# A change to a kernel

A Trainium2 kernel in raw Bass. Each change is traced through the code before it is run; then its result is given, and at the end why.

## The inputs

From the reference program:

~~~python
D_MODEL = 1024
BATCH = 1
SEQ = 512
DEPTH = 1
DEC_BATCH = 8
DEC_SEQ = 1
PAST_LEN = 4096
PAGE_SIZE = 128
D_CONV = D_MODEL
D_POOL = D_MODEL // 2
N_POOL_GROUPS = 4
POOL_GROUP = D_POOL // N_POOL_GROUPS
POOL_OUT_GROUP = D_MODEL // N_POOL_GROUPS
POOL_WINDOWS = (2, 4, 8, 16)
POOL_STATE = max(POOL_WINDOWS) - 1
CONV_WIDTH = 3
D_FF = ((8 * D_MODEL // 3 + 127) // 128) * 128
ALPHA = (2.0 * DEPTH) ** 0.25
BETA = (8.0 * DEPTH) ** -0.25
LN_EPS = 1e-5
SPLITS = [D_CONV, 2 * D_CONV, 3 * D_CONV, 3 * D_CONV + D_POOL, 3 * D_CONV + D_POOL + D_MODEL]
D_IN = 3 * D_CONV + D_POOL + 2 * D_MODEL
kernel_name = "gated_conv_pool_macaron_deepnorm_step"
_drawn_inputs = setup_inputs
def setup_inputs(seed: int = 0) -> dict:
    key = jax.random.key(seed)
    ks = jax.random.split(key, 24)
    f32 = jnp.float32
    nrm = lambda k, shape, s: jax.random.normal(k, shape, f32) * s
    L = DEPTH
    return {
        "x_prompt": nrm(ks[0], (BATCH, SEQ, D_MODEL), 1.0),
        "x_sample": nrm(ks[1], (DEC_BATCH, DEC_SEQ, D_MODEL), 1.0),
        "state_conv": nrm(ks[2], (L, DEC_BATCH, CONV_WIDTH - 1, D_CONV), 1.0),
        "state_pool": nrm(ks[3], (L, DEC_BATCH, POOL_STATE, D_POOL), 1.0),
        "ln1_g": 1.0 + nrm(ks[4], (L, D_MODEL), 0.02),
        "ln1_b": nrm(ks[5], (L, D_MODEL), 0.02),
        "ffn1_wg": nrm(ks[6], (L, D_MODEL, D_FF), D_MODEL ** -0.5),
        "ffn1_wu": nrm(ks[7], (L, D_MODEL, D_FF), D_MODEL ** -0.5),
        "ffn1_wd": nrm(ks[8], (L, D_FF, D_MODEL), BETA * D_FF ** -0.5),
        "w_in": nrm(ks[9], (L, D_MODEL, D_IN), D_MODEL ** -0.5),
        "conv_w": nrm(ks[10], (L, CONV_WIDTH, D_CONV), CONV_WIDTH ** -0.5),
        "pool_w": nrm(ks[11], (L, N_POOL_GROUPS, POOL_GROUP, POOL_OUT_GROUP), POOL_GROUP ** -0.5),
        "pool_scale": 1.0 + nrm(ks[12], (L, D_MODEL), 0.02),
        "w_out": nrm(ks[13], (L, D_MODEL, D_MODEL), BETA * D_MODEL ** -0.5),
        "ln2_g": 1.0 + nrm(ks[14], (L, D_MODEL), 0.02),
        "ln2_b": nrm(ks[15], (L, D_MODEL), 0.02),
        "ffn2_wg": nrm(ks[16], (L, D_MODEL, D_FF), D_MODEL ** -0.5),
        "ffn2_wu": nrm(ks[17], (L, D_MODEL, D_FF), D_MODEL ** -0.5),
        "ffn2_wd": nrm(ks[18], (L, D_FF, D_MODEL), BETA * D_FF ** -0.5),
        "ln3_g": 1.0 + nrm(ks[19], (L, D_MODEL), 0.02),
        "ln3_b": nrm(ks[20], (L, D_MODEL), 0.02),
    }
def setup_inputs(seed=0):
    import zlib
    import numpy as np
    out = dict(_drawn_inputs(seed))
    spreads = {}
    factors = {'pool_scale': 8.0, 'ln2_g': 2.842, 'ln2_b': 2.844, 'ln3_g': 2.834, 'ln3_b': 2.948}
    for name, (base, spread) in spreads.items():
        noise = np.random.default_rng([zlib.crc32(name.encode()), seed]).standard_normal(out[name].shape)
        drawn = base * np.exp(spread * noise) if base else spread * noise
        out[name] = __import__('jax').numpy.asarray(drawn.astype(out[name].dtype))
    for name, factor in factors.items():
        out[name] = (out[name] * factor).astype(out[name].dtype)
    return out
~~~

## The kernel

This version passes the check below. Parts that the changes do not touch are left out, as marked.

~~~python
from contextlib import ExitStack
import concourse.bass as bass
from concourse import mybir
ALU = mybir.AluOpType
ACT = mybir.ActivationFunctionType
AX_X = mybir.AxisListType.X
F32 = mybir.dt.float32
F32R = mybir.dt.float32r
P = 128
LN_EPS = 1e-5
POOL_WINDOWS = (2, 4, 8, 16)
BLOCKS = 8
# ... lines 13 to 16 left out
    def on(self, ins):
        ins.then_inc(self.sem, 1)
        self.n += 1
        return self.n
def build(nc, x_prompt, x_sample, state_conv, state_pool, ln1_g, ln1_b, ffn1_wg, ffn1_wu, ffn1_wd,
# ... lines 22 to 29 left out
    ALPHA = (2.0 * depth) ** 0.25
    N = T + NS
    H = N // 2
    HB = T - H
    K = D // P
    HK = K // 2
    KF = FF // P
    G = len(POOL_WINDOWS)
    TT = T // P
    assert K == BLOCKS and KF == 22 and K == 2 * G and N % 4 == 0 and H <= 512
    GROUPS = (8, 6, 8)
    GROUP_AT = [sum(GROUPS[:g]) for g in range(len(GROUPS))]
    LAST_GROUP = len(GROUPS) - 1
    assert sum(GROUPS) == KF and LAST_GROUP == 2 and max(GROUPS[:-1]) == 2 * HK and not any(g % 2 for g in GROUPS)
    UNITS = [None]
# ... lines 45 to 49 left out
    NU = len(UNITS) - 1
    LAST_UP = KF - 1
    assert NU % 2 == 0 and UNITS[NU] == ("up", LAST_UP)
    DOWN_PAIR = (3, 0, 1, 3)
    CLOSING = [4, 4, 4]
    EARLY = [K - c for c in CLOSING]
# ... lines 56 to 64 left out
    with ExitStack() as ctx:
        def sb(name, shape, dt=F32):
            return ctx.enter_context(nc.sbuf_tensor(name, shape, dt))
        def sem(name):
            return ctx.enter_context(nc.semaphore(name))
        def phase(*tensors):
            with ExitStack() as over:
                return [over.enter_context(nc.sbuf_tensor(name, shape, dt)) for name, shape, dt in tensors]
        x32 = sb("x32", [P, K, N])
        xh = sb("xh", [P, K, N], F32R)
        [xl] = phase(("xl", [P, K, N], F32R))
        xl32 = sb("xl32", [P, K, N])
# ... lines 77 to 97 left out
        first_p, first_u, first_q = (temps[:, i * H:(i + 1) * H] for i in (4, 5, 6))
        first_uq = temps[:, 5 * H:7 * H]
# ... lines 100 to 103 left out
        wh_slot = wh[:].rearrange("p (s k) n -> p s (k n)", k=HK)
        wl_slot = wl[:].rearrange("p (s k) n -> p s (k n)", k=HK)
        raw_slot = raw[:].rearrange("p (s k) n -> p s (k n)", k=HK)
# ... lines 107 to 113 left out
        _, form32, _, mid32, even32 = phase(
            ("form_gap", [P, 4, HK * H], F32), ("form32", [P, 4, HK * H], F32),
            ("mid_gap", [P, MID_LO_AT - HID_AT], F32), ("mid32", [P, 3, HK, H], F32), ("even32", [P, 2, H], F32))
# ... lines 117 to 146 left out
        _, pext, psmp, win, q32, qh, ql, csb, uext, usmp, first, sampsum = phase(
            ("mix_gap", [P, HID_AT + TAILS], F32), ("pext", [P, WP], F32),
            ("psmp", [P, NS, 16], F32), ("win", [P, 2, WP], F32), ("q32", [P, N], F32),
            ("qh", [P, N], F32R), ("ql", [P, N], F32R), ("csb", [P, N], F32), ("uext", [P, 2 + T], F32),
            ("usmp", [P, NS, 3], F32), ("first", [P, 16], F32), ("sampsum", [P, NS], F32))
        assert WP + 16 * NS + 2 * WP + 4 * N + 2 + T + 4 * NS + 16 <= HID_LO_AT - HID_AT - TAILS
        _, ymix, vmix, sga, sgp, yp = phase(
            ("mix_gap2", [P, HID_LO_AT + EARLY_HID], F32), ("ymix", [P, N], F32), ("vmix", [P, N], F32),
            ("sga", [P, N], F32), ("sgp", [P, N], F32), ("yp", [P, 2, N], F32))
        assert 6 * N <= OPENED
        yrow, ysrow = phase(("yrow", [P, TT, D], F32), ("ysrow", [NS, D], F32))
        ps = ctx.enter_context(nc.psum_tensor("ps", [P, 8, 512], F32))
        def bank(pair, h):
            return ps[:, 2 * pair + h, 0:H]
        def pair_of(pair):
            return ps[:, 2 * pair:2 * pair + 2, 0:H]
        def two(ap):
            return ap.rearrange("p (h n) -> p h n", h=2)
        def half(ap, h):
            return ap[:, h * H:(h + 1) * H]
# ... lines 167 to 175 left out
        def group_of(f):
            return max(g for g in range(len(GROUPS)) if GROUP_AT[g] <= f)
# ... lines 178 to 187 left out
        x_ready = sem("x_ready")
# ... lines 189 to 192 left out
        lo_ready = sem("lo_ready")
        t13_made = sem("t13_made")
        t2_made = sem("t2_made")
        t4_made = sem("t4_made")
        t13_round = sem("t13_round")
        t24_round = sem("t24_round")
        t13_ready = sem("t13_ready")
# ... lines 200 to 203 left out
        w_used = sem("w_used")
        kept = sem("kept")
        p_taken = sem("p_taken")
        q_taken = sem("q_taken")
        u_taken = sem("u_taken")
# ... lines 209 to 243 left out
        ffn = [Ffn(1), Ffn(2)]
        norm = [Norm(1), Norm(2), Norm(3)]
        pads_made = sem("pads_made")
        p_link = sem("p_link")
        q_made = sem("q_made")
        q_round = sem("q_round")
        q_ready = sem("q_ready")
        c_copied = sem("c_copied")
        u_made = sem("u_made")
        ya_made = sem("ya_made")
        sga_made = sem("sga_made")
        sgp_made = sem("sgp_made")
        yp_copied = sem("yp_copied")
        a_gated = sem("a_gated")
        p_gated = sem("p_gated")
# ... lines 259 to 262 left out
        tails_copied = sem("tails_copied")
        tails_out = sem("tails_out")
# ... lines 265 to 270 stand in the diff
        for n in range(2):
            for j in range(4):
                counted(n, "open", j)
            for p in range(1, NU + 1):
# ... lines 275 to 284 left out
                counted(n, "P7", p)
            counted(n, "Q4", NU)
# ... lines 287 to 293 stand in the diff
        SET = ({"B11": 0, "B21": 1, "B22": 2, "T1": 3, "T3": 4, "T2": 5, "T4": 6},
               {"T4": 7, "B11": 8, "B21": 9, "B22": 10, "T1": 11, "T3": 12, "T2": 13})
        FOR = {"B11": "P1", "B21": "P2", "B22": "Q3", "T1": "Q5", "T3": "P7", "T2": "P6", "T4": "Q4"}
        RING, FIRST, MIXED, SECOND, LAST = ((wh, wl, raw), (first_hi, first_lo, first_raw), (mixed_hi, mixed_lo, mixed_raw),
                                            (second_hi, second_lo, second_raw), (last_hi, last_lo, last_raw))
        area, slot, lands, free, landed, hi_no, lo_no = {}, {}, {}, {}, {}, {}, {}
# ... lines 300 to 306 left out
        def place(what, at, size, product, loaded=True):
# ... lines 308 to 330 left out
        def unit_no(n, p):
            return NU * n + p
        def unit_place(n, p):
            for name, at in SET[p % 2].items():
                place((n, name, p), at, 1, (n, FOR[name], p), name[0] == "B")
            halves[0] += 1
            hi_no[n, p] = halves[0]
# ... lines 338 to 346 stand in the diff
            for p in range(1, NU + 1):
                unit_place(n, p)
            for d in range(K):
                chunk_place((n, "down", d), DOWN_AT[d], 2)
# ... lines 351 to 362 left out
        def block_of(what, k):
            hi, lo, _ = area[what]
            return hi[:, slot[what] * HK + k, :], lo[:, slot[what] * HK + k, :]
        def kblocks(p):
            return HK if UNITS[p][0] == "up" else GROUPS[UNITS[p][1]] // 2
        def slots(ap, at, p):
            return ap[:, at, 0:kblocks(p) * P]
        def thirteen(ap, n, p):
            return slots(ap, slice(slot[n, "T1", p], slot[n, "T1", p] + 2), p)
# ... lines 372 to 377 stand in the diff
                MID_NO[f] = len(MID_NO) + 1
        MIDS = [MID_NO[GROUP_AT[g] + GROUPS[g] - 1] for g in range(LAST_GROUP)]
# ... lines 380 to 390 left out
        def _(sp):
# ... lines 392 to 400 left out
            def load_unit(n, p):
                if UNITS[p][0] == "up":
                    f = UNITS[p][1]
                    b11, b21 = column(wg_v[n], f)[:, 0:HK, :], column(wg_v[n], f)[:, HK:K, :]
                    b12_, b22 = column(wu_v[n], f)[:, 0:HK, :], column(wu_v[n], f)[:, HK:K, :]
                else:
                    _, g, j = UNITS[p]
                    k0, k1 = GROUP_AT[g], GROUP_AT[g] + GROUPS[g]
                    b11, b21 = (column(wd_v[n], 2 * j)[:, k0 + i:k1:2, :] for i in range(2))
                    b12_, b22 = (column(wd_v[n], 2 * j + 1)[:, k0 + i:k1:2, :] for i in range(2))
# ... lines 411 to 544 left out
        def _(act):
            def copy(out, in_):
                return nc.scalar.activation(out, in_, ACT.Copy)
# ... lines 548 to 550 left out
            def round_unit(n, p):
                for name in ("B11", "B22", "B21"):
                    act.wait_ge(land[slot[n, name, p]], landed[n, name, p])
                s = slice(slot[n, "B11", p], slot[n, "B11", p] + 3)
# ... lines 555 to 561 stand in the diff
            def round_form(n, i):
                act.wait_ge(form_made, 4 * n + i + 1)
# ... lines 564 to 595 left out
            def ffn_steps(n):
# ... lines 597 to 600 left out
                def hid_up(f, pair):
                    act.wait_ge(s.hid_made, f + 1)
                    if f == 0:
                        act.wait_ge(w_used, number[n, "open", 3])
# ... lines 605 to 611 stand in the diff
                        copy(one_hi[:, one_at(f), :], bank(pair, 0))
                        ins = copy(rest_hi, bank(pair, 1))
# ... lines 614 to 616 left out
                def round_mid(f):
                    if f not in MID_NO:
                        return
                    act.wait_ge(s.mid_made, MID_NO[f])
                    i = (f - GROUP_AT[group_of(f)]) // 2
# ... lines 622 to 628 stand in the diff
                    x_bank = bank((p + 1) % 2, 1)
                    nc.scalar.activation(x_bank, x_bank, ACT.Silu).then_inc(s.on2, 1)
                def unit_steps(p):
                    was = UNITS[p - 1] or ("open", 1)
                    no = unit_no(n, p)
                    x_bank, z_bank = bank((p + 1) % 2, 1), bank(2, (p + 1) % 2)
                    down = UNITS[p][0] == "down"
# ... lines 636 to 658 stand in the diff
                        round_twenty_four(n, p + 1)
                    if was[0] != "down":
                        round_mid(was[1])
# ... lines 662 to 701 left out
            def norm_steps(n, last=False):
                s = norm[n]
                first = EARLY[n]
                def square_halves(h, tiles):
                    for i in tiles:
                        square_tile(n, first + CLOSING[n] * h + i, first + i, h)
                square_halves(0, range(CLOSING[n]))
                nc.scalar.activation(warm[:], ones_mean[:, 0:1], ACT.Sqrt)
                for h in range(2):
                    act.wait_ge(s.chain, 8 * h + 4)
                    nc.scalar.activation(root[:], variance[:], ACT.Sqrt).then_inc(s.rooted, 1)
                    if h == 0:
                        square_halves(1, BETWEEN[n].get("offset", ()))
                    elif last:
                        row_copies_of(0)
                    act.wait_ge(s.spread, 2 * h + 1)
                    copy(offset[:], bank(1, h)).then_inc(s.offset, 1)
                    if last and h == 1:
                        row_copies_of(1)
                    for kk in range(K // 2):
                        if h == 0 and kk + 1 < K // 2:
                            square_halves(1, BETWEEN[n].get(kk + 1, ()))
                        act.wait_ge(s.scaled, 4 * h + kk + 1)
                        for k in (2 * kk, 2 * kk + 1):
                            b = par[:, (2 * n + 1) * K + k:(2 * n + 1) * K + k + 1]
                            v = half(x32[:, k, :], h)
                            ins = nc.scalar.activation(v, v, ACT.Identity, bias=b)
                        ins.then_inc(s.biased, 1)
                        if not last:
                            act.wait_ge(s.biased, 4 * h + kk + 1)
                            copy(pair_tiles(xh, kk, h), pair_tiles(x32, kk, h)).then_inc(s.round, 1)
                    if h == 0:
                        square_halves(1, BETWEEN[n].get(K // 2, ()))
                if not last:
                    nc.scalar.activation(warm[:], ones_mean[:, 0:1], ACT.Sigmoid if n == 0 else ACT.Silu)
# ... lines 737 to 740 left out
            def reused(used, times):
                if times:
                    act.wait_ge(used, times)
            def mix_group(g):
                def next_chunk(j):
                    c = g * 12 + j + 6
                    round_chunk(("mix", c) if c < 12 * G else ("out", c - 12 * G))
                def copy_c(j, at):
                    act.wait_ge(w_used, number["mix", g * 12 + at])
                    reused(u_made, g * 2 + j)
                    copy(two(csb[:]), pair_of(1 if j == 0 else 0)).then_inc(c_copied, 1)
# ... lines 752 to 765 stand in the diff
                copy_c(0, 1)
# ... lines 767 to 779 stand in the diff
                gates(1, 10)
            for g in range(G):
# ... lines 782 to 810 left out
        def _(dve):
            tt, ts, stt = nc.vector.tensor_tensor, nc.vector.tensor_scalar, nc.vector.scalar_tensor_tensor
# ... lines 813 to 830 left out
            for k in range(K):
                dve.wait_ge(x_read[k % 2], k // 2 + 1)
                tt(xl[:, k, :], x32[:, k, :], xh[:, k, :].bitcast(F32), ALU.subtract).then_inc(x_ready, 1)
            dve.wait_ge(cols_made, K + 2)
            read.on(copy(par[:], ps[:, 7, 0:10 * K]))
# ... lines 836 to 862 stand in the diff
                tt(twenty_four(wl_slot, n, p), twenty_four(raw_slot, n, p), twenty_four(wh_slot, n, p).bitcast(F32),
                   ALU.subtract).then_inc(t24_ready, 1)
            def form_sums(n):
                done = 4 * n
# ... lines 867 to 869 left out
                dve.wait_ge(form_made, done + 2)
                tt(form(form32, 2), form(form32, 1), quarter(x32, 0, 1), ALU.add).then_inc(form_made, 1)
                tt(form(form32, 3), quarter(x32, 0, 0), quarter(x32, 1, 0), ALU.subtract).then_inc(form_made, 1)
                dve.wait_ge(form_made, done + 4)
# ... lines 874 to 880 stand in the diff
                    dve.wait_ge(s.gate_on, f + 1)
                    dve.wait_ge(w_used, number[n, "open", 2 * f + 1])
                    tt(pair_of(2 * f + 1), two(gate[f]), pair_of(2 * f + 1), ALU.mult).then_inc(s.hid_made, 1)
                def hid_rest(f, pair):
                    dve.wait_ge(s.hid_round, f + 1)
                    i = (f - GROUP_AT[group_of(f)]) // 2
                    def rest(lo, whole, hi):
                        return tt(lo, whole, hi.bitcast(F32), ALU.subtract)
                    if f % 2 == 0 and (group_of(f) < LAST_GROUP or f == GROUP_AT[-1]):
                        ins = rest(one_lo[:, one_at(f), :], bank(pair, 0), one_hi[:, one_at(f), :])
                        if f == GROUP_AT[-1]:
                            ins = rest(rest_lo, bank(pair, 1), rest_hi)
                    elif group_of(f) < LAST_GROUP:
                        ins = rest(two_lo[:, :, i, :], pair_of(pair), two_hi[:, :, i, :])
                    else:
                        i = f - GROUP_AT[-1] - 1
# ... lines 897 to 916 stand in the diff
                    dve.wait_ge(s.mid_round, MID_NO[f])
# ... lines 918 to 925 stand in the diff
                    dve.wait_ge(kept, 3 * unit_no(n, p) - 2)
                    tt(gate_sum, first_p, bank((p + 1) % 2, 0), ALU.add).then_inc(p_taken, 1)
                def up_first(p):
                    dve.wait_ge(w_used, number[n, "Q3", p])
# ... lines 930 to 935 left out
                def hid_pair(p):
                    f = UNITS[p][1]
                    dve.wait_ge(s.on1, f - 1)
                    dve.wait_ge(s.on2, f - 1)
                    dve.wait_ge(u_taken, unit_no(n, p))
# ... lines 941 to 972 stand in the diff
                        up_second(p - 1)
# ... lines 974 to 1006 stand in the diff
                    rest_thirteen(n, 1)
                    rest_twenty_four(n, 1)
                    dve.wait_ge(norm[1].biased, 8)
# ... lines 1010 to 1015 stand in the diff
                form_rest(n, 1)
                if n == 0:
                    rest_twenty_four(n, 1)
                form_rest(n, 2)
# ... lines 1020 to 1051 stand in the diff
                    dve.wait_ge(s.centred, m + 1)
                    if n_added:
                        dve.wait_ge(s.c_sum, n_added)
                    tt(part(tile_sum), part(tile_sum) if n_added else x32[:, 0, :], c, ALU.add).then_inc(s.c_sum, 1)
# ... lines 1056 to 1058 left out
                    tt(part(square_sum), part(square_sum), part(square), ALU.add).then_inc(s.q_sum, 1)
                first = EARLY[n]
                for t in range(1, first):
# ... lines 1062 to 1071 stand in the diff
                        if h == 0:
                            dve.wait_ge(s.half_done, i + 1)
                        else:
# ... lines 1075 to 1081 stand in the diff
                    link.n = 8 * h
                    def then(ins):
                        dve.wait_ge(s.chain, link.on(ins))
                    var, t, r = variance[:], newton[:], root[:]
                    dve.wait_ge(s.stats, h + 1)
# ... lines 1087 to 1093 stand in the diff
                    then(stt(t, t, -0.5, var, ALU.mult, ALU.mult))
                    then(stt(r, t, 1.5, r, ALU.add, ALU.mult))
# ... lines 1096 to 1118 left out
                    tile_halves(1, between.get(K // 2, ()))
                tile_halves(0, range(CLOSING[n]))
                for h in range(2):
# ... lines 1122 to 1128 stand in the diff
            dve.wait_ge(const_ready, 3 + max(POOL_WINDOWS) - 1)
            dve.wait_ge(pads_made, 2)
            for g, w in enumerate(POOL_WINDOWS):
# ... lines 1132 to 1155 left out
                for j in range(2):
# ... lines 1157 to 1184 left out
                    stt(vmix[:], yp[:, j, :], par[:, 6 * K + t:6 * K + t + 1], sgp[:],
                        ALU.mult, ALU.mult).then_inc(p_gated, 1)
                    dve.wait_ge(a_gated, t + 1)
                    dve.wait_ge(p_gated, t + 1)
                    tt(ymix[:], ymix[:], vmix[:], ALU.add).then_inc(m_made, 1)
# ... lines 1190 to 1200 stand in the diff
            dve.wait_ge(y_turned, TURNED_LEFT)
            copy(ysrow[:, 0:512], ps[0:NS, ROW_BANK[TT], :]).then_inc(y_copied[1], 1)
            dve.wait_ge(y_turned, TURNED_LEFT + 2)
            copy(yrow[:, TT - 1, 512:1024], ps[:, ROW_BANK[TT - 1] + 1, :]).then_inc(y_copied[1], 1)
        @block.tensor
        def _(pe):
            mm = nc.tensor.matmul
            used = Signal(w_used)
            def done(ins, *what):
                assert used.on(ins) == number[what]
            def run(out, blocks_, start=True, more=False):
                count = sum(not callable(b) for b in blocks_)
                n = 0
                for b in blocks_:
                    if callable(b):
                        b()
                        continue
                    (hi, lo), vh, vl = b
                    n += 1
                    mm(out, hi, vh, start=start and n == 1, stop=False, skip_group_check=more)
                    mm(out, hi, vl, start=False, stop=False, skip_group_check=more)
                    ins = mm(out, lo, vh, start=False, stop=n == count, skip_group_check=more)
                return ins
# ... lines 1224 to 1240 left out
            def product(what, pair):
# ... lines 1242 to 1267 left out
            def opening(chunks, n, sums_at):
# ... lines 1269 to 1283 left out
                for h in range(2):
# ... lines 1285 to 1292 left out
                    for j in range(4):
# ... lines 1294 to 1297 left out
                        if j == 0:
                            if h == 0:
                                pe.wait_ge(lo_ready, lo_no[chunks[3]])
                            for k in range(K):
# ... lines 1302 to 1308 stand in the diff
                s = norm[n]
                additions = EARLY[n] - 1 + CLOSING[n] * (h + 1)
                for what, sums, done in ((0, tile_sum, s.c_sum), (4, square_sum, s.q_sum)):
                    pe.wait_ge(done, additions)
# ... lines 1313 to 1340 left out
            def ffn_steps(n):
# ... lines 1342 to 1365 left out
                def second(p):
# ... lines 1367 to 1375 left out
                def unit(p):
                    q, no = (p + 1) % 2, unit_no(n, p)
                    y_bank, x_bank, z_bank = bank(q, 0), bank(q, 1), bank(2, q)
                    down = UNITS[p][0] == "down"
# ... lines 1380 to 1422 left out
                def down_tiles():
# ... lines 1424 to 1433 left out
                        done(run_both(DOWN_PAIR[d], [tile(d, nk - 1)], start=False), n, "down", d)
                    for d in range(2, EARLY[2 * n]):
                        pe.wait_ge(lo_ready, lo_no[n, "down", d])
                        tiles = [tile(d, k) for k in range(nk)]
# ... lines 1438 to 1444 stand in the diff
                down_tiles()
                def pair_free(i):
# ... lines 1447 to 1484 left out
            def mix_group(g, opened):
                def wproduct(at, pair):
                    product(("mix", g * 12 + at), pair)
                if not opened:
# ... lines 1489 to 1491 left out
                    wproduct(1, 1)
                    pe.wait_ge(ya_made, g * 2)
                    wproduct(2, 2)
# ... lines 1495 to 1507 stand in the diff
                wproduct(6, 3)
                pe.wait_ge(yp_copied, g * 2 + 1)
                wproduct(7, 0)
# ... lines 1511 to 1529 left out
            for d in range(1, EARLY[1]):
# ... lines 1531 to 1535 left out
                tiles = m_tiles(d, range(K))
# ... lines 1537 to 1594 left out
    _, _, ps, dp = inputs["state_pool"].shape
# ... lines 1596 to 1603 left out
~~~

## The check

Each version is built for the chip and then run in the instruction-level simulator with its race detector on. The run must end, and the outputs must be finite and agree with the reference within bounds. A version can fail by a data race, a semaphore race, a deadlock, NaN or inf, wrong values, a read of memory that it has not written, or a refusal by the build. The simulator fills memory that was never written with NaN and refuses most reads of bytes that still belong to an earlier tile.

## Change 1, to the kernel above

~~~diff
--- before.py
+++ after.py
@@ -265,6 +265,7 @@
         pool_minus = sem("pool_minus")
         y_turned = sem("y_turned")
         y_copied = [sem("y_copied_act"), sem("y_copied_dve")]
+        MIX_ORDER = [0, 1, 2, 3, 5, 6, 7, 8, 4, 9, 10, 11] + list(range(12, 12 * G))
         number = {}
         def counted(*what):
             number[what] = len(number) + 1
@@ -287,7 +288,7 @@
             for d in range(K):
                 counted(n, "down", d)
             if n == 0:
-                for c in range(12 * G):
+                for c in MIX_ORDER:
                     counted("mix", c)
                 for d in range(K):
                     counted("out", d)
@@ -338,9 +339,9 @@
             for name in ("B11", "B21", "B22"):
                 halves[1] += 1
                 lo_no[n, name, p] = halves[1]
-        DOWN_AT = (8, 10, 12, 2, 0, 4, 6, 8)
-        MIX_AT = (2, 10, 12, 0, 4, 6, 8)
-        OUT_AT = (12, 6, 8, 10, 0, 4, 2)
+        DOWN_AT = (8, 10, 0, 2, 12, 4, 6, 8)
+        MIX_AT = (0, 2, 10, 12, 6, 8, 4)
+        OUT_AT = (10, 12, 6, 8, 4, 0, 2)
         for n in range(2):
             for j in range(4):
                 open_place((n, "open", j), j, (FIRST, SECOND)[n], 0)
@@ -372,6 +373,10 @@
         def twenty_four(ap, n, p):
             lower, upper = sorted((slot[n, "T2", p], slot[n, "T4", p]))
             return slots(ap, slice(lower, upper + 1, upper - lower), p)
+        def thirteen_whole(n, p):
+            return ps[:, 6:8, 0:kblocks(p) * P] if p > 2 else thirteen(raw_slot, n, p)
+        def fourth_whole(i):
+            return even32[:, 0, :] if i == 0 else half(xl32[:, i, :], 1)
         MID_NO = {}
         for f in range(GROUP_AT[-1]):
             if f not in GROUP_AT:
@@ -555,7 +560,9 @@
                 copy(slots(wh_slot, s, p), slots(raw_slot, s, p)).then_inc(hi_ready, 1)
             def round_thirteen(n, p):
                 act.wait_ge(t13_made, unit_no(n, p))
-                copy(thirteen(wh_slot, n, p), thirteen(raw_slot, n, p)).then_inc(t13_round, 1)
+                if p > 2 and free[n, "T1", p]:
+                    act.wait_ge(w_used, max(free[n, "T1", p], free[n, "T3", p]))
+                copy(thirteen(wh_slot, n, p), thirteen_whole(n, p)).then_inc(t13_round, 1)
             def round_twenty_four(n, p):
                 act.wait_ge(t4_made, unit_no(n, p))
                 copy(twenty_four(wh_slot, n, p), twenty_four(raw_slot, n, p)).then_inc(t24_round, 1)
@@ -605,7 +612,7 @@
                     i = (f - GROUP_AT[group_of(f)]) // 2
                     if group_of(f) < LAST_GROUP and f % 2 == 0:
                         copy(one_hi[:, one_at(f), :], bank(pair, 0))
-                        ins = copy(even32[:], pair_of(pair))
+                        ins = copy(even32[:, 1, :], bank(pair, 1))
                     elif group_of(f) < LAST_GROUP:
                         ins = copy(two_hi[:, :, i, :], pair_of(pair))
                     elif f == GROUP_AT[-1]:
@@ -622,7 +629,7 @@
                     if f % 2:
                         ins = copy(mid_hi[:, :, i, :], mid32[:, :, i, :])
                     if f % 2 == 0 or i == 0:
-                        ins = copy(half(xh[:, i, :], 1), half(xl32[:, i, :], 1))
+                        ins = copy(half(xh[:, i, :], 1), fourth_whole(i))
                     ins.then_inc(s.mid_round, 1)
                 def second_gate(p):
                     act.wait_ge(w_used, number[n, "Q4", p])
@@ -636,23 +643,23 @@
                     def keep(out, in_, sign, taken):
                         if no > 1:
                             act.wait_ge(taken, no - 1)
-                        nc.scalar.activation(out, in_, ACT.Copy, scale=0.5 * sign if down else 1.0).then_inc(kept, 1)
+                        nc.scalar.activation(out, in_, ACT.Copy, scale=sign if down else 1.0).then_inc(kept, 1)
                     act.wait_ge(w_used, number[n, "P1", p])
-                    keep(first_p, x_bank, 1, p_taken)
-                    act.wait_ge(w_used, number[n, "Q5", p])
-                    keep(first_q, z_bank, 1, q_taken)
+                    keep(first_p, x_bank, 1.0, p_taken)
                     if p < NU:
                         round_thirteen(n, p + 1)
                     else:
                         round_chunk((n, "down", 0))
-                    if was[0] == "up":
-                        second_gate(p - 1)
+                    act.wait_ge(w_used, number[n, "Q5", p])
+                    keep(first_q, z_bank, 1.0, q_taken)
                     if p < NU:
                         round_unit(n, p + 1)
                     else:
                         round_chunk((n, "down", 1))
+                    if was[0] == "up":
+                        second_gate(p - 1)
                     act.wait_ge(w_used, number[n, "P6", p])
-                    keep(first_u, x_bank, -1, u_taken)
+                    keep(first_u, x_bank, -1.0, u_taken)
                     if was[0] == "up":
                         hid_up(was[1], p % 2)
                     if p < NU:
@@ -752,14 +759,23 @@
                 def gates(j, at):
                     act.wait_ge(w_used, number["mix", g * 12 + at])
                     reused(a_gated, g * 2 + j)
-                    nc.scalar.activation(two(sga[:]), pair_of(2 if j == 0 else 3), ACT.Sigmoid).then_inc(sga_made, 1)
-                    next_chunk(at)
+                    sga_of, sgp_of = (0, 1) if g == j == 0 else ((2, 3), (3, 1))[j]
+                    nc.scalar.activation(two(sga[:]), pair_of(sga_of), ACT.Sigmoid).then_inc(sga_made, 1)
+                    next_chunk(at if g + j else 4)
                     act.wait_ge(w_used, number["mix", g * 12 + at + 1])
                     reused(p_gated, g * 2 + j)
-                    nc.scalar.activation(two(sgp[:]), pair_of(3 if j == 0 else 1), ACT.Sigmoid).then_inc(sgp_made, 1)
-                    next_chunk(at + 1)
+                    nc.scalar.activation(two(sgp[:]), pair_of(sgp_of), ACT.Sigmoid).then_inc(sgp_made, 1)
+                    if g + j:
+                        next_chunk(at + 1)
+                        round_m(j)
+                def round_m(j):
                     act.wait_ge(m_made, g * 2 + (j + 1))
                     copy(mh[:, g * 2 + j, :], ymix[:]).then_inc(m_round, 1)
+                def copy_yp():
+                    act.wait_ge(w_used, number["mix", g * 12 + 4])
+                    reused(p_gated, g * 2)
+                    for j in range(2):
+                        copy(two(yp[:, j, :]), pair_of(j + 2 if g == 0 else j)).then_inc(yp_copied, 1)
                 next_chunk(0)
                 act.wait_ge(q_made, g + 1)
                 copy(qh[:], q32[:]).then_inc(q_round, 1)
@@ -767,13 +783,18 @@
                 next_chunk(1)
                 next_chunk(2)
                 next_chunk(3)
-                act.wait_ge(w_used, number["mix", g * 12 + 4])
-                reused(p_gated, g * 2)
-                for j in range(2):
-                    copy(two(yp[:, j, :]), pair_of(j)).then_inc(yp_copied, 1)
-                next_chunk(4)
-                gates(0, 5)
-                copy_c(1, 7)
+                if g == 0:
+                    gates(0, 5)
+                    copy_c(1, 7)
+                    copy_yp()
+                    round_m(0)
+                    next_chunk(5)
+                    next_chunk(6)
+                else:
+                    copy_yp()
+                    next_chunk(4)
+                    gates(0, 5)
+                    copy_c(1, 7)
                 next_chunk(7)
                 next_chunk(8)
                 next_chunk(9)
@@ -836,27 +857,36 @@
             read.on(copy(conv_state[:].rearrange("p k b s -> p (k b s)"), ps[:, 7, 128:128 + K * NS * CS]))
             read.on(copy(pool_state[:].rearrange("p g b s -> p (g b s)"), ps[:, 6, 0:G * NS * PS]))
             def weight_sums(n, p):
-                b11, b21, b22, t1, t2, t4 = (slot[n, name, p] for name in ("B11", "B21", "B22", "T1", "T2", "T4"))
+                b11, b22, t2 = (slot[n, name, p] for name in ("B11", "B22", "T2"))
                 no, cols = unit_no(n, p), kblocks(p) * P
                 for name in ("B11", "B22"):
                     dve.wait_ge(land[slot[n, name, p]], landed[n, name, p])
                 dve.wait_ge(b12_in[p % 2], 16 * (NU // 2 * n + (p + 1) // 2))
-                if free[n, "T1", p]:
+                if p <= 2 and free[n, "T1", p]:
                     dve.wait_ge(w_used, max(free[n, "T1", p], free[n, "T3", p]))
-                tt(thirteen(raw_slot, n, p), slots(raw_slot, slice(b11, b22 + 1, 2), p),
+                if p == 3:
+                    dve.wait_ge(ffn[n].hid_ready, 2)
+                elif p > 3:
+                    dve.wait_ge(t13_ready, no - 1)
+                whole = thirteen_whole(n, p)
+                tt(whole, slots(raw_slot, slice(b11, b22 + 1, 2), p),
                    b12[:, p % 2, 0:cols].unsqueeze(1).broadcast_to([P, 2, cols]), ALU.add).then_inc(t13_made, 1)
                 dve.wait_ge(t13_made, no)
                 if free[n, "T2", p]:
                     dve.wait_ge(w_used, free[n, "T2", p])
-                tt(slots(raw_slot, t2, p), slots(raw_slot, t1, p), slots(raw_slot, b22, p), ALU.add).then_inc(t2_made, 1)
+                tt(slots(raw_slot, t2, p), whole[:, 0, :], slots(raw_slot, b22, p), ALU.add).then_inc(t2_made, 1)
+            def last_sum(n, p):
+                b21, t2, t4 = (slot[n, name, p] for name in ("B21", "T2", "T4"))
+                no = unit_no(n, p)
                 dve.wait_ge(t2_made, no)
                 dve.wait_ge(land[b21], landed[n, "B21", p])
                 if free[n, "T4", p]:
                     dve.wait_ge(w_used, free[n, "T4", p])
                 tt(slots(raw_slot, t4, p), slots(raw_slot, t2, p), slots(raw_slot, b21, p), ALU.add).then_inc(t4_made, 1)
             def rest_thirteen(n, p):
+                dve.wait_ge(t2_made, unit_no(n, p))
                 dve.wait_ge(t13_round, unit_no(n, p))
-                tt(thirteen(wl_slot, n, p), thirteen(raw_slot, n, p), thirteen(wh_slot, n, p).bitcast(F32),
+                tt(thirteen(wl_slot, n, p), thirteen_whole(n, p), thirteen(wh_slot, n, p).bitcast(F32),
                    ALU.subtract).then_inc(t13_ready, 1)
             def rest_twenty_four(n, p):
                 dve.wait_ge(t24_round, unit_no(n, p))
@@ -874,7 +904,6 @@
             def form_rest(n, i):
                 dve.wait_ge(form_round, 4 * n + i + 1)
                 tt(form_lo[:, i, :], form32[:, i, :], form_hi[:, i, :].bitcast(F32), ALU.subtract).then_inc(form_ready, 1)
-            SCALED_IN = {2: (0, 1), 4: (2, 3), 6: (4,), 8: (5,), 9: (6,), 10: (7,)}
             def up_steps(n):
                 s = ffn[n]
                 def hid_opened(f):
@@ -897,20 +926,24 @@
                         ins = rest(two(late_lo[:, i, :]), pair_of(pair), two(late_hi[:, i, :]))
                     ins.then_inc(s.hid_ready, 1)
                 step = Signal(s.mid_step)
-                def fourth_sum(i):
-                    return tt(half(xl32[:, i, :], 1), even32[:, 0, :], even32[:, 1, :], ALU.subtract)
+                def fourth_sum(f, pair):
+                    ins = tt(fourth_whole((f - GROUP_AT[group_of(f)]) // 2), bank(pair, 0), even32[:, 1, :], ALU.subtract)
+                    ins.then_inc(s.mid_made if f in MID_NO else s.mid_step, 1)
+                    if f not in MID_NO:
+                        step.n += 1
                 def mid_sums(f, pair):
                     i = (f - GROUP_AT[group_of(f)]) // 2
                     dve.wait_ge(s.hid_round, f + 1)
                     if f % 2 == 0:
-                        fourth_sum(i).then_inc(s.mid_made, 1)
+                        fourth_sum(f, pair)
                         return
-                    first = step.on(tt(mid32[:, 0, i, :], even32[:, 1, :], bank(pair, 1), ALU.subtract))
-                    if i == 0:
-                        fourth_sum(i)
+                    if i:
+                        dve.wait_ge(s.mid_made, MID_NO[f - 1])
+                    else:
+                        dve.wait_ge(s.mid_step, step.n)
+                    first = step.on(stt(mid32[:, 1, i, :], fourth_whole(i), -1.0, bank(pair, 1), ALU.mult, ALU.subtract))
+                    tt(mid32[:, 0, i, :], even32[:, 1, :], bank(pair, 1), ALU.subtract)
                     dve.wait_ge(s.mid_step, first)
-                    second = step.on(tt(mid32[:, 1, i, :], mid32[:, 0, i, :], even32[:, 0, :], ALU.subtract))
-                    dve.wait_ge(s.mid_step, second)
                     tt(mid32[:, 2, i, :], mid32[:, 1, i, :], bank(pair, 0), ALU.add).then_inc(s.mid_made, 1)
                 def mid_rest(f):
                     i = (f - GROUP_AT[group_of(f)]) // 2
@@ -918,8 +951,7 @@
                     if f % 2:
                         ins = tt(mid_lo[:, :, i, :], mid32[:, :, i, :], mid_hi[:, :, i, :].bitcast(F32), ALU.subtract)
                     if f % 2 == 0 or i == 0:
-                        ins = tt(half(xl[:, i, :], 1), half(xl32[:, i, :], 1), half(xh[:, i, :], 1).bitcast(F32),
-                                 ALU.subtract)
+                        ins = tt(half(xl[:, i, :], 1), fourth_whole(i), half(xh[:, i, :], 1).bitcast(F32), ALU.subtract)
                     ins.then_inc(s.mid_ready, 1)
                 def gate_first(p):
                     dve.wait_ge(w_used, number[n, "P2", p])
@@ -941,32 +973,35 @@
                     dve.wait_ge(q_taken, unit_no(n, p))
                     both = pair_of((p + 1) % 2)
                     tt(both, two(up_sum), both, ALU.mult).then_inc(s.hid_made, 1)
+                def onto(p, y, product):
+                    if UNITS[p][1] == 0:
+                        return stt(y, y, 2.0 * ALPHA, product, ALU.mult, ALU.add)
+                    return tt(y, y, product, ALU.add)
                 def down_first(p):
                     j, q, no, done = UNITS[p][2], (p + 1) % 2, unit_no(n, p), parts_no(p - 1)
-                    dve.wait_ge(norm[2 * n].turn, 2 * j + 2)
                     if done:
                         dve.wait_ge(s.part, done)
+                    else:
+                        residual_free(2 * n)
                     dve.wait_ge(kept, 3 * no)
                     a, b = half(x32[:, 2 * j, :], 0), x32[:, 2 * j + 1, :]
-                    tt(a, a, first_p, ALU.add).then_inc(p_taken, 1)
-                    tt(b, b, first_uq, ALU.add).then_inc(u_taken, 1)
+                    onto(p, a, first_p).then_inc(p_taken, 1)
+                    onto(p, b, first_uq).then_inc(u_taken, 1)
                     dve.wait_ge(p_taken, no)
                     dve.wait_ge(w_used, number[n, "P2", p])
-                    stt(a, bank(q, 0), 0.5, a, ALU.mult, ALU.add)
+                    tt(a, a, bank(q, 0), ALU.add)
                     dve.wait_ge(u_taken, no)
                     dve.wait_ge(w_used, number[n, "Q3", p])
                     b = half(b, 0)
-                    stt(b, bank(2, q), 0.5, b, ALU.mult, ALU.add).then_inc(s.part, 1)
+                    tt(b, b, bank(2, q), ALU.add).then_inc(s.part, 1)
                 def down_second(p):
                     j = UNITS[p][2]
                     dve.wait_ge(w_used, number[n, "P7", p])
                     y = half(x32[:, 2 * j + 1, :], 1)
-                    stt(y, bank((p + 1) % 2, 1), -0.5, y, ALU.mult, ALU.add).then_inc(q_taken, 1)
+                    tt(y, y, bank((p + 1) % 2, 1), ALU.subtract).then_inc(q_taken, 1)
                 def down_fourth(p):
-                    j = UNITS[p][2]
                     dve.wait_ge(w_used, number[n, "Q4", p])
-                    y = half(x32[:, 2 * j, :], 1)
-                    stt(y, bank((p + 1) % 2, 1), 0.5, y, ALU.mult, ALU.add).then_inc(s.part, 1)
+                    onto(p, half(x32[:, 2 * UNITS[p][2], :], 1), bank((p + 1) % 2, 1)).then_inc(s.part, 1)
                 def unit_steps(p):
                     was, now = UNITS[p - 1] or ("open", 1), UNITS[p]
                     if was[0] == "up":
@@ -974,33 +1009,29 @@
                     elif was[0] == "down":
                         down_second(p - 1)
                     f, pair = (was[1], p % 2 if was[0] == "up" else 3) if was[0] != "down" else (None, None)
-                    even = f is not None and f % 2 == 0
                     if p < NU:
                         weight_sums(n, p + 1)
-                        if not even:
-                            rest_thirteen(n, p + 1)
+                        rest_thirteen(n, p + 1)
+                        last_sum(n, p + 1)
                     if was[0] == "up":
                         hid_pair(p - 1)
                     elif was[0] == "down":
                         down_fourth(p - 1)
-                    if p < NU and even:
-                        rest_thirteen(n, p + 1)
                     if f in MID_NO and f % 2:
                         if f - 1 in MID_NO:
                             mid_rest(f - 1)
                         mid_sums(f, pair)
-                    if was[0] == "up":
+                    elif f is not None and f % 2 == 0 and group_of(f) < LAST_GROUP:
+                        mid_sums(f, pair)
+                    if was[0] == "up" or p == 1:
                         hid_rest(f, pair)
-                    if f in MID_NO and f % 2 == 0:
-                        mid_sums(f, pair)
-                    if p < NU:
-                        rest_twenty_four(n, p + 1)
-                    scale_residual(2 * n, SCALED_IN.get(p, ()))
                     if now[0] == "up":
                         gate_first(p)
                         up_first(p)
                     else:
                         down_first(p)
+                    if p < NU:
+                        rest_twenty_four(n, p + 1)
                     if f in MID_NO and f % 2:
                         mid_rest(f)
                 if n == 1:
@@ -1010,6 +1041,7 @@
                 form_sums(n)
                 if n == 0:
                     weight_sums(n, 1)
+                    last_sum(n, 1)
                 form_rest(n, 0)
                 if n == 0:
                     rest_thirteen(n, 1)
@@ -1020,32 +1052,29 @@
                 form_rest(n, 3)
                 hid_opened(0)
                 hid_opened(1)
+                mid_sums(0, 1)
                 hid_rest(0, 1)
-                hid_rest(1, 3)
                 for p in range(1, NU + 1):
                     unit_steps(p)
                 up_second(NU)
                 hid_pair(NU)
                 hid_rest(LAST_UP, (NU + 1) % 2)
                 dve.wait_ge(s.part, parts_no(NU))
-            def scale_residual(n, tiles):
-                if tiles:
-                    dve.wait_ge(x_ready, K) if n == 0 else dve.wait_ge(norm[n - 1].ready, K)
-                for k in tiles:
-                    ts(x32[:, k, :], x32[:, k, :], ALPHA, None, ALU.mult).then_inc(norm[n].turn, 1)
-            def norm_steps(n, taken, pairs, weight, last=False):
+            def residual_free(n):
+                dve.wait_ge(x_ready, K) if n == 0 else dve.wait_ge(norm[n - 1].ready, K)
+            def norm_steps(n, taken, pairs, last=False):
                 s = norm[n]
-                dve.wait_ge(s.turn, K)
+                scaled = ALPHA if n == 1 else 1.0
                 dve.wait_ge(w_used, taken(0))
                 y = two(x32[:, 0, :])
-                stt(y, pair_of(pairs[0]), weight, y, ALU.mult, ALU.add).then_inc(s.turn, 1)
-                dve.wait_ge(s.turn, K + 1)
+                stt(y, y, scaled, pair_of(pairs[0]), ALU.mult, ALU.add).then_inc(s.turn, 1)
+                dve.wait_ge(s.turn, 1)
                 copy(two(xh[:, 0, :]), y).then_inc(s.turn, 1)
                 dve.wait_ge(s.shift, 2)
                 tt(y, y, pair_of(2), ALU.subtract).then_inc(s.centred, 1)
                 for t in range(1, K):
                     y = two(x32[:, t, :])
-                    tt(y, y, pair_of(2), ALU.subtract).then_inc(s.shifted, 1)
+                    stt(y, y, scaled, pair_of(2), ALU.mult, ALU.subtract).then_inc(s.shifted, 1)
                 def add(m, c, h=None):
                     n_added = m - 1
                     part = (lambda a: a) if h is None else (lambda a: half(a, h))
@@ -1062,10 +1091,11 @@
                     dve.wait_ge(w_used, taken(t))
                     dve.wait_ge(s.shifted, t)
                     y = two(x32[:, t, :])
-                    stt(y, pair_of(pairs[t]), weight, y, ALU.mult, ALU.add).then_inc(s.centred, 1)
+                    tt(y, y, pair_of(pairs[t]), ALU.add).then_inc(s.centred, 1)
                     add(t, x32[:, t, :])
                 if n == 1:
                     weight_sums(1, 1)
+                    last_sum(1, 1)
                 def tile_halves(h, tiles):
                     for i in tiles:
                         t = first + i
@@ -1075,7 +1105,7 @@
                             dve.wait_ge(w_used, taken(t))
                         dve.wait_ge(s.shifted, t)
                         y = half(x32[:, t, :], h)
-                        stt(y, bank(i, h), weight, y, ALU.mult, ALU.add).then_inc(s.centred, 1)
+                        tt(y, y, bank(i, h), ALU.add).then_inc(s.centred, 1)
                         add(first + CLOSING[n] * h + i, y, h)
                 def normalise(h):
                     link = Signal(s.chain)
@@ -1087,7 +1117,7 @@
                     then(copy(means[:], ps[0:HQ, h, 0:8]))
                     then(tt(var, means[:, 0:4], means[:, 0:4], ALU.mult))
                     then(tt(var, means[:, 4:8], var, ALU.subtract))
-                    then(ts(var, var, 0.0, LN_EPS, ALU.max, ALU.add))
+                    then(ts(var, var, 0.0, LN_EPS if n == 1 else 4.0 * LN_EPS, ALU.max, ALU.add))
                     dve.wait_ge(s.rooted, h + 1)
                     then(nc.vector.reciprocal(r, r))
                     then(tt(t, r, r, ALU.mult))
@@ -1122,7 +1152,7 @@
                     normalise(h)
             dve.wait_ge(x_ready, K)
             up_steps(0)
-            norm_steps(0, lambda t: number[0, "down", t], DOWN_PAIR, 0.5)
+            norm_steps(0, lambda t: number[0, "down", t], DOWN_PAIR)
             link = Signal(p_link)
             def then(ins):
                 dve.wait_ge(p_link, link.on(ins))
@@ -1190,11 +1220,11 @@
                     dve.wait_ge(m_made, t + 1)
                     dve.wait_ge(m_round, t + 1)
                     tt(ml[:, t, :], ymix[:], mh[:, t, :].bitcast(F32), ALU.subtract).then_inc(m_ready, 1)
-                scale_residual(1, (2 * g, 2 * g + 1))
-            norm_steps(1, lambda t: number["out", t], (0, 1, 0, 1), 1.0)
+            residual_free(1)
+            norm_steps(1, lambda t: number["out", t], (0, 1, 0, 1))
             dve.wait_ge(tails_out, 64)
             up_steps(1)
-            norm_steps(2, lambda t: number[1, "down", t], DOWN_PAIR, 0.5, last=True)
+            norm_steps(2, lambda t: number[1, "down", t], DOWN_PAIR, last=True)
             for i, t in enumerate(range(ROWS_A, TT)):
                 dve.wait_ge(y_turned, ROWS_A + i + 1)
                 copy(yrow[:, t, 0:512], ps[:, ROW_BANK[t], :]).then_inc(y_copied[1], 1)
@@ -1302,7 +1332,7 @@
                                 hi_products(3, k, h)
             def shift_sums(n):
                 s = norm[n]
-                pe.wait_ge(s.turn, K + 2)
+                pe.wait_ge(s.turn, 2)
                 for h in range(2):
                     mm(bank(2, h), ones_tile[:], half(xh[:, 0, :], h), start=True, stop=True).then_inc(s.shift, 1)
             def stat_sums(n, h):
@@ -1438,7 +1468,7 @@
                         if d == 2:
                             tiles.insert(3, lambda: shift_sums(2 * n))
                         elif d == 3:
-                            pe.wait_ge(norm[2 * n].turn, K + 1)
+                            pe.wait_ge(norm[2 * n].turn, 1)
                         done(run_both(DOWN_PAIR[d], tiles), n, "down", d)
                 for p in range(1, NU + 1):
                     unit(p)
@@ -1495,13 +1525,34 @@
                     pe.wait_ge(sga_made, g * 2)
                     wproduct(3, 3)
                 pool_part = ("mix", g * 12 + 4)
-                pe.wait_ge(lo_ready, lo_no[pool_part])
-                pe.wait_ge(q_ready, g + 1)
+                def pooled(pairs):
+                    pe.wait_ge(lo_ready, lo_no[pool_part])
+                    pe.wait_ge(q_ready, g + 1)
+                    for j in range(2):
+                        for h in range(2):
+                            ins = run(bank(pairs[j], h), [(block_of(pool_part, j), half(qh[:], h), half(ql[:], h))])
+                    done(ins, *pool_part)
+                if g == 0:
+                    pe.wait_ge(p_link, 4)
+                    wproduct(5, 0)
+                    pe.wait_ge(c_copied, 1)
+                    wproduct(6, 1)
+                    pe.wait_ge(sga_made, 1)
+                    wproduct(7, 0)
+                    pe.wait_ge(sgp_made, 1)
+                    wproduct(8, 1)
+                    pe.wait_ge(u_made, 1)
+                    pe.wait_ge(ya_made, 1)
+                    pooled((2, 3))
+                    pe.wait_ge(yp_copied, 1)
+                    wproduct(9, 2)
+                    pe.wait_ge(yp_copied, 2)
+                    wproduct(10, 3)
+                    pe.wait_ge(u_made, 2)
+                    wproduct(11, 1)
+                    return
                 pe.wait_ge(c_copied, g * 2 + 1)
-                for j in range(2):
-                    for h in range(2):
-                        ins = run(bank(j, h), [(block_of(pool_part, j), half(qh[:], h), half(ql[:], h))])
-                done(ins, *pool_part)
+                pooled((0, 1))
                 pe.wait_ge(u_made, g * 2 + 1)
                 wproduct(5, 2)
                 pe.wait_ge(ya_made, g * 2 + 1)
~~~

### Trace

1. Hunks in order.
- `MIX_ORDER` renumbers `w_used` for the first mix group.
- `DOWN_AT`, `MIX_AT`, `OUT_AT` move weight slots.
- `thirteen_whole` puts T1/T3 into `ps[:, 6:8]` for p > 2; `fourth_whole` puts tile 0 into `even32[:, 0, :]`.
- `round_thirteen` gains a `w_used` wait; `hid_up` copies only `bank(pair, 1)` into `even32[:, 1, :]`.
- ACT's unit order moves; `keep` loses its 0.5.
- `gates`, `round_m`, `copy_yp` reorder group 0 on ACT.
- `weight_sums` is split, with `last_sum`; `rest_thirteen` gains a `t2_made` wait.
- `mid_sums`, `fourth_sum` and the DVE unit order change.
- `onto` and `residual_free` replace `scale_residual`; norms 0 and 2 use doubled sums and `4.0 * LN_EPS`, and `turn` counts 1 and 2.
- PE gets a group 0 order with `pooled((2, 3))`.

2. Arithmetic of the residual. For group 0, `onto` gives 2·ALPHA·x + product; group 1 adds with `tt`; the last down product is added with `scaled` 1.0. All parts become twice the old sum. Half 0 and half 1 of tile 2j get their factor in `down_first` and `down_fourth`; tile 2j+1 gets it over its full width from `first_uq`, and `down_second` then subtracts P7. Each element is scaled once. Doubling multiplies variance by 4, and `4.0 * LN_EPS` matches. Norm 1 applies ALPHA once: tile 0 in the first `stt`, tiles 1..7 in the `shifted` `stt`. Values agree.

3. `turn` waits. Old counts K+1 and K+2 become 1 and 2; `shift_sums` waits 2, `down_tiles` waits 1. `turn` is incremented at y and at the xh copy, so both are reached. The removed wait `s.turn >= K` in `norm_steps` is replaced by `dve.wait_ge(s.part, parts_no(NU))` for norms 0 and 2 and by `residual_free(1)` for norm 1.

4. Are banks 6 and 7 free at p = 3? Opening f = 1 uses pair 3. `hid_rest(1, 3)` now runs in `unit_steps(1)` through `or p == 1`, after `mid_sums(1, 3)`, and brings `hid_ready` to 2. `weight_sums(n, 3)` runs in `unit_steps(2)` behind `hid_ready >= 2`. Units use pairs 0, 1 and banks 4, 5. For p = 4 the wait is `t13_ready >= no - 1`; that count follows `t13_round` (ACT's read) and `t2_made` (DVE's T2 read). The last unit is the same. Width is `kblocks(p) * P`, 512 or 384 fp32, inside one bank.

5. Operands: T2 is PSUM plus SBUF, `rest_thirteen` PSUM minus SBUF, `fourth_sum` PSUM minus SBUF, the `stt` in `mid_sums` SBUF and PSUM. Each VectorE instruction has one PSUM tensor input, the limit given by the Trainium skill's PSUM page, and the PSUM write is fp32.

6. Is bank 6 read by two engines at once? After `t13_made >= no`, ACT copies `ps[:, 6:8]` while DVE's T2 sum reads `whole[:, 0, :]`. Nothing printed orders these two reads. The Trainium skill, PSUM page, says two engines reading one bank and quadrant collide on silicon, reads against reads included. No bytes change, so it is not a data race in the ordinary sense; whether the check's bank-conflict test counts read pairs is not settled by the printed lines. This stays open as the main risk.

7. `wh`/`wl` T1 and T3 for p > 2. ACT waits `max(free[n, "T1", p], free[n, "T3", p])` before writing `wh`; DVE writes `wl` after `t13_round`, so the slot's old products are behind it. The raw T1 slot is simply unused there.

8. Mid sums. f = 0: `mid_sums(0, 1)` makes e0 − e1 into `even32[:, 0, :]`, `mid_step` 1. f = 1 waits `mid_step` 1, then −(e0 − e1) − o1, which equals the old (e1 − o1) − e0; the last sum adds o0 after `first`. f = 2 increments `mid_made` to 2 (`MID_NO[2]`), and f = 3 waits that. f = 8 is absent from `MID_NO`, so it uses `mid_step`, f = 9 waits `step.n`. `even32[:, 0, :]` is overwritten at f = 8, after `mid_rest(1)` followed ACT's `round_mid(1)`. ACT's next write of `even32[:, 1, :]` follows `round_mid` of the odd f, which waits `mid_made`. Ordered.

9. ACT unit order. `round_thirteen(n, p + 1)` before Q5 needs `t13_made`, which DVE makes early in `unit_steps(p)`; PE does Q5 without that rounding. `second_gate(p - 1)` after `round_unit` feeds `hid_pair`, which follows `last_sum` on DVE. `round_twenty_four` finds `t4_made` already issued. In unit NU, `round_chunk((n, "down", 0))` may wait for the slot of unit NU - 1's P2; `gate_first`'s P2 wait precedes `up_first`'s Q3 wait. PE's full order is left out, and no cycle appears.

10. Group 0 on PE: 5→pair 0 after `p_link` 4, 6→1 after `c_copied` 1, 7→0 after `sga_made`, 8→1 after `sgp_made`, pool→2, 3 after `u_made` and `ya_made`, 9→2 and 10→3 after `yp_copied` 1 and 2, 11→1 after `u_made` 2. ACT reads match: gates (0, 1), `copy_c(1, 7)` from pair 0, yp from `j + 2`, then gates (3, 1). The number order equals PE's, so `done` asserts hold. Whether four links finish all pair 0 reads lies in left-out lines.

11. Chunks in group 0: `next_chunk` runs 0, 1, 2, 3, 4, 5, 6, 7 and on, rounding 6 to 13 in turn. Chunk 11 takes chunk 4's slot and is rounded after `copy_yp`, which waited product 4. `round_m(0)` comes after `copy_yp`, so `m_made` 1 can arrive. No deadlock.

12. Slots at the end of the mix. Chunks 41, 42, 43, 44 sit at 10, 12, 6, 8, and out 0..3 reuse those. At g = 3, `next_chunk(9)` waits chunk 44, which needs `yp_copied` 8; `copy_yp` already ran. It closes.

13. Weighing. Values, counts, slots and orders hold. The riskiest new access is the T1/T3 sum in banks 6 and 7: its writes are closed by `dve.wait_ge(t13_ready, no - 1)`, while the simultaneous reads of bank 6 remain a silicon hazard. A pass is forecast narrowly; a bank conflict is the likeliest failure.

Verdict before the run: it passes the check (chance of passing: 60 in 100).

### Result

The version failed with a data race.

~~~text
PsumBankConflict: PSUM bank conflict (core 0): DVE READ(ps) and the earlier Activation READ(ps) both use PSUM bank 6, partitions 0-31, and nothing orders them: the earlier instruction is Activation instruction #37 and engine DVE is only synchronized with Activation instructions through #34.
Prior Instruction I-1322 : ACT Activation wait:S[w_used]>=10 out=[dt.float32r@wh_set+5632:[[7168, 128], [1, 1024]]] in=[dt.float32@ps_set+3072:[[4096, 128], [1, 1024]], 0, 1, 0] func=ActivationFunctionType.Copy  update:S[t13_round]++1
Current Instruction I-3250 : DVE TensorTensor wait:S[w_used]>=8 out=[dt.float32@raw_set+6656:[[7168, 128], [1, 512]]] in=[dt.float32@ps_set+3072:[[4096, 128], [1, 512]], dt.float32@raw_set+5120:[[7168, 128], [1, 512]]] op=AluOpType.add  update:S[t2_made]++1
~~~

## Trying a fix

Step 6 found this: ACT's `t13_round` copy (I-1322) and DVE's `t2_made` sum (I-3250) both read bank 6 unordered. DVE must wait for `t13_round`. Separately, step 8 missed that `mid_rest(f - 1)` overwrites `xl`, likely `xl32`'s bytes, before `mid_sums(f)` reads them; swap the two.

~~~diff
--- before.py
+++ after.py
@@ -873,4 +873,6 @@
                    b12[:, p % 2, 0:cols].unsqueeze(1).broadcast_to([P, 2, cols]), ALU.add).then_inc(t13_made, 1)
                 dve.wait_ge(t13_made, no)
+                if p > 2:
+                    dve.wait_ge(t13_round, no)
                 if free[n, "T2", p]:
                     dve.wait_ge(w_used, free[n, "T2", p])
@@ -1019,7 +1021,7 @@
                         down_fourth(p - 1)
                     if f in MID_NO and f % 2:
+                        mid_sums(f, pair)
                         if f - 1 in MID_NO:
                             mid_rest(f - 1)
-                        mid_sums(f, pair)
                     elif f is not None and f % 2 == 0 and group_of(f) < LAST_GROUP:
                         mid_sums(f, pair)
~~~

The T2 read now follows ACT's copy. `rest_thirteen` already takes the same wait immediately afterwards, and ACT's copy does not need T2, so no cycle is added. In the mid sums, `mid_step` completes the read of the fourth whole before `mid_rest` overwrites it, and the `mid_ready` order stays. The first fault stopped the run early, so left-out orders, such as `p_link` 4 in mix group 0, remain the main risk. Chance of passing: 77 in 100.

The patched version passed the check.

The run confirms that no unordered pair of reads is left in bank 6; the patched version was not run on a chip. The patch cures the fault and gives up the overlap of the T2 sum with ACT's copy. A wait on `t2_made` in `round_thirteen`, for p > 2, would also order them. The swap of `mid_rest(f - 1)` and `mid_sums(f, pair)` was not tested alone, so the run does not prove its need.

## Why change 1 failed

The rule is the Trainium skill's PSUM page and the message: two engines that touch one bank and 32-partition quadrant with nothing to order them conflict, reads included. In the kernel before change 1 these sums lay in `raw_slot`, in SBUF, so both reads were harmless.

On a chip the outputs would be at risk if the reads met: the PSUM page measured status 1004 and mostly wrong data for colliding ScalarE and VectorE reads. This kernel on a chip: not run.

The trace in hindsight. Step 6 found the exact pair and that "Nothing printed orders these two reads", then left it open: "No bytes change, so it is not a data race in the ordinary sense". What was passed over is that the PSUM page which the step cites also says that colliding readers mostly get wrong data, so the outputs are at stake although the two accesses write nothing to the bank; the result reports the pair as a data race. An unordered pair of reads on two engines was therefore already the finding, before any run.

Step 4 is true but does not reach the fault: its `t13_ready` wait protects the next unit's write, not the two reads within one unit. Step 13 says "Values, counts, slots and orders hold", which is false of the order of these two reads and, if `xl` and `xl32` share bytes, of the values of the mid sums, and it forecasts a pass. Step 6 was right about the pair; only its weight was wrong.

Step 8 follows f = 2 to f = 3 and ends with "Ordered", but passes over `mid_rest(f - 1)`, which change 1 leaves in front of `mid_sums(f, pair)`. It writes `half(xl[:, i, :], 1)`. `phase` releases `xl` just before `xl32` is allocated, so the two likely share bytes, and for i > 0 the new `stt` would then read the remainder in place of the sum. Before the change `mid_sums` for odd f took both even halves from `even32`, so at i > 0 that order was harmless. No run showed this fault.

To carry over. When a change moves a buffer from SBUF to PSUM, list every pair of engines that touch the same bank and quadrant, reads against reads included, and require that waits order them, directly or through other instructions; two readers on different engines released by one increment, with nothing else to order them, were safe in SBUF but conflict in PSUM.
